# A change to a kernel

A Trainium2 kernel in raw Bass. Each change is traced through the code before it is run; then its result is given, and at the end why.

## The inputs

From the reference program:

~~~python
D_MODEL = 1024
BATCH = 1
SEQ = 256
DEPTH = 2
GRID_W = 64
CTX_LEN = 256
N_MIXERS = 3
N_POOL_LAYERS = len(range(0, DEPTH, N_MIXERS))
N_DIFF_LAYERS = len(range(1, DEPTH, N_MIXERS))
N_NAT_LAYERS = len(range(2, DEPTH, N_MIXERS))
D_FF = ((8 * D_MODEL // 3 + 255) // 256) * 256
N_MOD = 9
POOL_WINDOWS = (2, 4, 8, 16)
POOL_GROUPS = len(POOL_WINDOWS)
POOL_GW = D_MODEL // POOL_GROUPS
DIFF_HEADS = 8
DIFF_HD = D_MODEL // DIFF_HEADS // 2
NAT_HEADS = 16
NAT_HD = D_MODEL // NAT_HEADS
NAT_WIN_ROWS = 8
NAT_WIN_COLS = 16
ROPE_THETA = 10000.0
Q_BLOCK = 128
NORM_EPS = 1e-6
HEAD_DIM = 64
N_A_LAYERS = DEPTH // 2
N_B_LAYERS = DEPTH - N_A_LAYERS
MEM_LEN = 256
MEM_HEADS = 4
MEM_W = MEM_HEADS * HEAD_DIM
RWKV_HEADS = (D_MODEL - MEM_W) // HEAD_DIM
RWKV_W = RWKV_HEADS * HEAD_DIM
DECAY_LORA = 64
AAA_LORA = 64
GATE_LORA = 128
RWKV_SHIFT_W = 3 * RWKV_W + DECAY_LORA + AAA_LORA + GATE_LORA
A_IN_W = RWKV_SHIFT_W + MEM_W
DIL_GROUP_HEADS = 4
BLOCK = 128
def setup_inputs(seed=0):
    out = dict(first_inputs(seed))
    for name, value in second_inputs(seed + 1).items():
        if name != "x":
            out[name + "_2"] = value
    return out
def setup_inputs(seed=0):
    import zlib
    import numpy as np
    out = dict(_drawn_inputs(seed))
    spreads = {}
    factors = {'ffn_pre_norm_2': 4.526,
     'mix_norm_2': 3.098,
     'ffn_post_norm_2': 5.571,
     'mem_norm_2': 8.0,
     'mem_q_norm_2': 8.0,
     'mem_k_norm_2': 8.0,
     'a_w_up_2': 4.593,
     'a_a0_2': 3.288,
     'a_kk_scale_2': 51.008,
     'a_k_a_2': 5.88,
     'a_lnx_g_2': 26.386,
     'a_lnx_b_2': 53.551,
     'b_q_norm_2': 8.0,
     'kv_norm_2': 8.0,
     'kv_k_norm_2': 8.0,
     'rel_bias_2': 12.093}
    for name, (base, spread) in spreads.items():
        noise = np.random.default_rng([zlib.crc32(name.encode()), seed]).standard_normal(out[name].shape)
        drawn = base * np.exp(spread * noise) if base else spread * noise
        out[name] = __import__('jax').numpy.asarray(drawn.astype(out[name].dtype))
    for name, factor in factors.items():
        out[name] = (out[name] * factor).astype(out[name].dtype)
    return out
~~~

## The kernel

This version passes the check below. Parts that the changes do not touch are left out, as marked.

~~~python
import math
from contextlib import ExitStack
import numpy as np
import concourse.bass as bass
from concourse import mybir
D = 1024
KT = D // 128
NX = 256
NTOK = 512
DFF = 2816
GROUPS = DFF // 256
CHUNK = 2048
# ... lines 13 to 130 left out
LATE = (5, 7)
# ... lines 132 to 142 left out
FIRST = {}
TILE0 = []
DONE = []
for _kind, _i, _tiles in STREAM:
    FIRST[_kind, _i] = len(DONE)
# ... lines 148 to 155 left out
BANKS = 4
# ... lines 157 to 161 left out
    def ffn(w_in, w_out):
        gate, up = cols(w_in[:, :DFF]), cols(w_in[:, DFF:])
        down = [w_out[r:r + 256].reshape(2, 128, D).transpose(1, 0, 2) for r in range(0, DFF, 256)]
        return gate, up, down
# ... lines 166 to 218 left out
def build(nc, W, ADA, CB, XT, MEMT, VEC, CST, PM, BT, REL, LAM, W0B, LORA, GUP, OUT, stop=None):
# ... lines 220 to 230 left out
    with ExitStack() as ctx:
        def sb(name, shape, dt=f32):
            return ctx.enter_context(nc.sbuf_tensor(name, shape, dt))
        def sem(name):
            return ctx.enter_context(nc.semaphore(name))
# ... lines 236 to 240 left out
        with nc.sbuf_tensor("hh", [128, KT, NTOK], f32r) as hh, nc.sbuf_tensor("hl", [128, KT, NTOK], f32r) as hl:
            pass
        with nc.sbuf_tensor("off_h", [128, SHIFT], f32), nc.sbuf_tensor("hh2", [128, KT, NTOK], f32r) as hh2, nc.sbuf_tensor("hl2", [128, KT, NTOK], f32r) as hl2:
            pass
        big = sb("big", [128, 2 * KT * NTOK + 64])
        with nc.sbuf_tensor("ah", [128, 2, NTOK], f32r) as ah, nc.sbuf_tensor("al", [128, 2, NTOK], f32r) as al:
            pass
        with nc.sbuf_tensor("off_a", [128, SHIFT], f32), nc.sbuf_tensor("ah2", [128, 2, NTOK], f32r) as ah2, nc.sbuf_tensor("al2", [128, 2, NTOK], f32r) as al2:
            pass
        hid = sb("hid", [128, 4 * NTOK + 64])
        wide, narrow = (hh, hl, ah, al), (hh2, hl2, ah2, al2)
# ... lines 252 to 259 left out
        rstd = sb("rstd", [128, NTOK])
# ... lines 261 to 263 left out
        ps_g = ctx.enter_context(nc.psum_tensor("ps_g", [128, 2, 512], f32))
        ps_u = ctx.enter_context(nc.psum_tensor("ps_u", [128, 2, 512], f32))
        ps_o = ctx.enter_context(nc.psum_tensor("ps_o", [128, 4, 512], f32))
# ... lines 267 to 269 left out
        def C(name, n=128):
            return cst[:, cat[name]:cat[name] + n]
        ident, ones, blk = C("ident"), C("ones"), C("blk")
        BANK = [ps_g[:, 0, :], ps_g[:, 1, :], ps_u[:, 0, :], ps_u[:, 1, :]]
# ... lines 274 to 278 left out
        o_free = sem("o_free")
# ... lines 280 to 293 left out
        me_sq, me_sum, me_std, me_inv, me_t, me_hi, me_ready = (sem(n) for n in (
# ... lines 295 to 318 left out
        ada_junk = cut(scr, 0, 2 * D, "p (v k) -> p v k", v=2)
        ada_w = cut(scr, 2 * D, ADA_SLOTS * D, "p (s k) -> p s k", k=D)
        ada_c = cst[:, cat["cos"]:cat["cos"] + 2 * D].rearrange("p (v k) -> p v k", v=2)
        mod_cols = mods[:].rearrange("p l t v -> p (l t v)")
        ROWS = [slice(row, row + 4) for row in ADA_ROWS]
# ... lines 324 to 331 left out
        mem_sq = [tsq[:, d * NTOK + NX:(d + 1) * NTOK] for d in range(KT)]
# ... lines 333 to 366 left out
        VAR = [BANK[0], BANK[3]]
        MEAN = [BANK[i % 2][:, NX * (i // 2):NX * (i // 2 + 1)] for i in range(4)] + [BANK[2].rearrange("p (i n) -> p i n", n=NX)]
        Y_SQ = [lower[:, 8:10, :], lower[:, 10:12, :], hid[:, 1024:1536].rearrange("p (i n) -> p i n", n=NX)]
        INV = [ps_o[:, 0, 0:256], ps_o[:, 1, 0:256], ps_o[:, 1, 256:512]]
        FREE = [ps_o[:, 3, :], ps_g[:, 0, :], ps_u[:, 0, :], ps_u[:, 1, :], ps_g[:, 1, :]]
        be = cut(hid, 1536, 256, "p (u n) -> p u n", u=2)
        ka = cut(hid, 1792, 256, "p (u n) -> p u n", u=2)
        rp = cut(rstd, 0, 256, "p (u n) -> p u n", u=2)
        st2 = cut(rstd, 256, 128, "p (c n) -> p c n", n=64)
# ... lines 376 to 378 left out
        bias = [cut(scr, at, 768, "p (g n) -> p g n", g=3) for at in (8192, 8960, 0, 768)]
        NB = len(bias)
# ... lines 381 to 384 left out
        SUBLN_BACK = [ps_g[:, 0, :], ps_g[:, 1, :], ps_u[:, 0, :], ps_u[:, 1, :]]
        subln_sums = [ps_o[:, 2, :], ps_u[:, 1, :]]
# ... lines 387 to 394 left out
        MEM_BANKS = [ps_o[:, 3:4, :], ps_u[:, 1:2, :], ps_o[:, 2:3, :]]
        A_BANKS, Z_BANKS, G_BANKS = [BANK[0], BANK[1], ps_o[:, 2, :]], [BANK[2], BANK[3], ps_o[:, 3, :]], [BANK[0], BANK[1], BANK[2]]
        HN_MEM = [ps_o[:, 3, :], BANK[3]]
        third = lambda banks, i: banks[i // 2][:, NX * (i % 2):NX * (i % 2 + 1)]
        def in_bank(t):
            return ps_o[:, (TILE0[FIRST["a_in", 0]] + t) % 2, 0:NX]
        def q_bank(t):
            return ps_o[:, (TILE0[FIRST["b_q", 0]] + t) % 2, 0:NX]
        def is_mem(g):
            return AT0[1] <= g < AT0[3]
        def att_scores(g):
            return MEM_BANKS[(g - AT0[1]) % 3] if is_mem(g) else ps_g if g % 2 == 0 else ps_u
        def att_flip(g, b, w=1):
            return MEM_BANKS[(g - AT0[1]) % 3][:, 0, 256 + 128 * b:256 + 128 * (b + w)] if is_mem(g) else ps_o[:, b // 4, b % 4 * 128:(b % 4 + w) * 128]
        def att_out(g):
            if is_mem(g):
                return MEM_BANKS[(g - AT0[1]) % 3][:, 0, 0:128]
            return ps_o[:, 1, 128 * (g % 2):128 * (g % 2) + 128] if g < DIFF_UNITS else ps_o[:, 2 + g % 2, 0:128]
        gate_scaled = tsq[:, 2048:3072].rearrange("p (j n) -> p j n", j=2)[:, :, 0:NX]
        def late_group(f):
            return LATE.index(f) * GROUPS
        def late_bank(f):
            return ps_o[:, TILE0[FIRST["ffn", f]] % BANKS, 0:NX]
        def pool_bank(u):
            return (ps_u[:, 0, :], ps_u[:, 1, :], ps_g[:, 1, :])[u % 3].rearrange("p (b e) -> p b e", b=2)
        two = lambda v: v.rearrange("p (u n) -> p u n", u=2)
        HEADS = lambda h: (h // 2, slice(64 * (h % 2), 64 * (h % 2) + 64))
        def att_diff(g0):
            units = []
            for h in range(DIFF_HEADS):
                for tt in range(2):
                    t = slice(tt * 128, (tt + 1) * 128)
                    units.append(dict(
                        scores=[((slice(0, 128), j, slice(0, 512)), q_d[64 * j:64 * j + 64, h, t], k_d[64 * j:64 * j + 64, h, :])
                                for j in range(2)], width=512, subs=2, nb=4, rows=slice(0, 128),
                        v=[v_d[:, b, h * 128:(h + 1) * 128] for b in range(4)], y=y_all[:, h, t], bias=None))
            return units
        def att_mem(l):
            units = []
            for h in range(4):
                k, r = HEADS(h)
                for tt in range(2):
                    t = slice(tt * 128, (tt + 1) * 128)
                    units.append(dict(
                        scores=[((slice(0, 128), 0, slice(0, 256)), mem_q[l][r, k, t], mem_k[r, k, :])], width=256, subs=1, nb=2,
                        rows=r, v=[mem_v[:, b, h * 64:(h + 1) * 64] for b in range(2)],
                        y=y_all[r, (6 if l == 0 else 2) + k, t], bias=None))
            return units
        def att_dil():
            units = []
            for j in range(4):
                for tt in range(2):
# ... lines 447 to 453 left out
                    units.append(dict(scores=sc_, width=768, subs=1, nb=6, rows=r, v=v, y=y_all[r, k, t], bias=(j, tt)))
# ... lines 455 to 460 left out
        QKV_T0 = TILE0[FIRST["qkv", 0]]
# ... lines 462 to 464 left out
        def qkv_bank(i):
            T = QKV_T0 + i
            return ps_o[:, T % BANKS if i < 4 else 2 + T % 2, :]
# ... lines 468 to 486 left out
        def _(sp):
# ... lines 488 to 496 left out
            for d in range(0, KT, 2):
                sp.wait_ge(o_free, freed(TILE0[-1] + d + 2))
# ... lines 499 to 501 left out
        def _(pool):
# ... lines 503 to 508 left out
            def ada_load(b, slot, i=None, per=0):
                at = (b - ADA_B0) * 128
                rows = ADA[at:at + 128, :] if i is None else ADA[ds(i * (per * 128) + at, 128), :]
                pool.dma_start(ada_w[:, slot, :], rows).then_inc(ad_here[slot], 16)
# ... lines 513 to 535 left out
            pool.wait_ge(o_free, freed(TILE0[FIRST["ffn", 3]]))
# ... lines 537 to 540 left out
            pool.wait_ge(o_free, freed(TILE0[FIRST["ffn", 5]]))
# ... lines 542 to 546 left out
            for u, unit in enumerate(ATT[3]):
                j, tt = unit["bias"]
                if u >= NB:
                    pool.wait_ge(at_m, DIL0 + u - NB + 1)
                pool.dma_start(bias[u % NB], bass.AP(bias_rows, j * 512 + tt * 128, [[1, 128], [2048, 3], [1, 256]])).then_inc(at_b[u % NB], 16)
# ... lines 552 to 554 left out
        def _(act):
            hh, hl, ah, al = wide
# ... lines 557 to 560 left out
                act.wait_ge(act_seq, st["seq"])
            def split_hi(n, i=None, step=1, per=SLOTS):
                if n >= PADDED:
                    return
                off = 0 if i is None else i
                act.wait_ge(w_here[n % SLOTS], off * (16 * per // SLOTS) + 16 * (n // SLOTS + 1))
                if n >= SLOTS:
                    act.wait_ge(mm_done, off * step + DONE[n - SLOTS])
                nc.scalar.activation(whi[:, n % SLOTS, :], wraw[:, n % SLOTS, :], ACT.Copy).then_inc(w_hi, 1)
# ... lines 570 to 576 stand in the diff
                    act.wait_ge(h_ready, st["h"])
                if not again:
# ... lines 579 to 584 stand in the diff
                        memory_out(memory, 0)
                    act.wait_ge(nm_sum, k + 1)
                    by_half = N == NTOK and then is None
                    if by_half:
                        nc.scalar.activation(rstd[:, HALVES[0]], ps_g[:, 0, HALVES[0]], ACT.Sqrt, bias=C("eps", 1), scale=1.0 / D).then_inc(nm_std0, 1)
                    rest = HALVES[1] if by_half else slice(0, N)
                    nc.scalar.activation(rstd[:, rest], ps_g[:, 0, rest], ACT.Sqrt, bias=C("eps", 1), scale=1.0 / D).then_inc(nm_std, 1)
                if memory is not None:
                    memory_out(memory, 1)
                if n and mode == "split":
                    act.wait_ge(mm_done, DONE[n - 1])
                if part is not None:
                    act.wait_ge(ad_col, (1, 3, 5, 6)[part])
                units = [(d, j) for d in rows for j in range(N // NX)]
                if N == NTOK and then is None:
                    units.sort(key=lambda unit: unit[1])
                for d, j in units:
                    st["t"] += 1
                    if mode == "final":
                        continue
                    act.wait_ge(nm_t, st["t"])
                    src_t = tsq[:, d * NTOK + j * NX:d * NTOK + (j + 1) * NX]
                    dst = hh[:, d, o + j * NX:o + (j + 1) * NX]
                    if B is None:
                        nc.scalar.activation(dst, src_t, ACT.Copy).then_inc(nm_hi, 1)
                    else:
                        nc.scalar.activation(dst, src_t, ACT.Identity, bias=B(d, j)).then_inc(nm_hi, 1)
                    st["h"] += 1
                    if then is not None:
                        then(2 * d + j)
                    if memory is not None and d % 4 == 3:
                        memory_out(memory, 2 + d // 4)
                while st["late"]:
                    split_hi(st["late"].pop())
            def late_norm(f, g, ready, read, o):
# ... lines 620 to 622 left out
                nc.scalar.activation(cols[:, 61:62], C("eps", 1), ACT.Sqrt)
                act.wait_ge(mm_done, DONE[read])
                for d in range(KT):
                    ready(act, d)
                    nc.scalar.activation(hh[:, d, o:o + NX], x[:, d, 0:NX], ACT.Identity, scale=g(d)).then_inc(nm_hi, 1)
                    nc.scalar.activation(tsq[:, d * NTOK:d * NTOK + NX], x[:, d, 0:NX], ACT.Square).then_inc(nm_sq, 1)
                st["h"] += KT
                while st["late"]:
                    split_hi(st["late"].pop())
                act.wait_ge(nm_sum, k + 1)
                nc.scalar.activation(rstd[:, 0:NX], late_bank(f), ACT.Sqrt, bias=C("eps", 1), scale=1.0 / D).then_inc(nm_std, 1)
            def after(n):
                return lambda eng, d: eng.wait_ge(o_free, freed(TILE0[n] - KT + d + 1))
            def memory_squares(l):
                act.wait_ge(m_in, 16 * (l + 1))
                for d in range(KT):
                    nc.scalar.activation(mem_sq[d], mem_x[:, d, :], ACT.Square).then_inc(me_sq, 1)
            def memory_std(l):
                act.wait_ge(me_sum, l + 1)
                nc.scalar.activation(rstd[:, NX:NTOK], ps_u[:, 0, 0:NX], ACT.Sqrt, bias=C("eps", 1), scale=1.0 / D).then_inc(me_std, 1)
            def memory_hi(l):
                if l:
                    act.wait_ge(mm_done, DONE[FIRST["ffn", 6] - 1])
                for d in range(KT):
                    act.wait_ge(me_t, l * KT + d + 1)
                    nc.scalar.activation(hh[:, d, MEM_HALF[l]], mem_t[d], ACT.Copy).then_inc(me_hi, 1)
            def memory_out(l, q):
                n = FIRST["memkv", l]
                act.wait_ge(mm_done, DONE[n - 1] + q + 1)
                src = ps_o[:, (TILE0[n] + q) % BANKS, 0:NX]
                dst = mem_k[:, q, :] if q < 2 else mem_v[:, q - 2, :]
                nc.scalar.activation(dst, src, ACT.Copy).then_inc(o_free, 1)
            def ffn(f, N, then=None):
                n0, g0 = FIRST["ffn", f], f * GROUPS
                sg = tsq[:, 0:1024].rearrange("p (j n) -> p j n", j=2)
                tmp = tsq[:, 1024:2048].rearrange("p (j n) -> p j n", j=2)
                def silu(done, group, scaled):
                    if group is not None:
                        act.wait_ge(u_mul, group)
                    if f in LATE:
                        act.wait_ge(g_scaled, scaled)
                    else:
                        act.wait_ge(mm_done, done)
                    src = gate_scaled if f in LATE else ps_g[:, :, 0:N]
                    nc.scalar.activation(sg[:, :, 0:N], src, ACT.Silu).then_inc(g_act, 1)
                def hidden(group):
                    act.wait_ge(u_mul, group + 1)
                    nc.scalar.activation(ah[:, :, 0:N], tmp[:, :, 0:N], ACT.Copy).then_inc(a_hi, 1)
                per, step, _, _, n_down, n_last = ffn_pass(f)
                if f == 0:
                    act.wait_ge(cb_in, 16)
                    nc.scalar.activation(ada_c, ada_c, ACT.Silu).then_inc(ad_c, 1)
                lg = late_group(f) if f in LATE else 0
                silu(DONE[n0], g0 or None, lg + 1)
                split_hi(n0 + 3)
                split_hi(n0 + 4)
                hidden(g0)
                if then is not None:
                    then()
                with act.Fori(0, GROUPS - 1) as i:
                    if f not in LATE:
                        split_hi(n0 + 5, i, step, per)
                    silu(i * step + DONE[n0 + 2], i + (g0 + 1), i + (lg + 2))
                    if f in LATE:
                        split_hi(n0 + 5, i, step, per)
                    split_hi(n0 + 6, i, step, per)
                    act.wait_ge(mm_done, i * step + DONE[n_down])
                    hidden(i + (g0 + 1))
                    split_hi(n0 + 7, i, step, per)
                st["late"].append(n_last + SLOTS)
                act.wait_ge(a_ready, g0 + GROUPS)
# ... lines 694 to 697 left out
            def mod(l, a):
                return lambda d, j: mods[:, l, 24 * a + d, j:j + 1]
            def head_norm():
                st["hn"] += 1
                act.wait_ge(hn_sum, st["hn"])
                nc.scalar.activation(head_rows, BANK[3][0:16, 0:NX], ACT.Sqrt, bias=C("eps", 1)[0:16], scale=1.0 / 64).then_inc(hn_std, 1)
            def split_y(src, nt, width=NX):
                nc.scalar.activation(hh[:, 0:nt, 0:width], src, ACT.Copy).then_inc(y_hi, 1)
            def attention(a):
# ... lines 707 to 717 left out
                def exp(u):
# ... lines 719 to 724 left out
                    for j in range(unit["subs"]):
                        src = bank[:, j, 0:w] if unit["bias"] is None else probs[g % 2][:, 0:w]
                        ins = nc.scalar.activation(probs[g % 2][:, j * w:(j + 1) * w], src, ACT.Exp, bias=cols[:, 4 * (g % 2) + j:4 * (g % 2) + j + 1],
# ... lines 728 to 730 left out
            def subln_root(part):
                act.wait_ge(sl_sum, part + 1)
                nc.scalar.activation(subln_rows[part], subln_sums[part][32:40, 0:NX], ACT.Sqrt, bias=C("eps", 1)[32:40], scale=1.0 / 128).then_inc(sl_std, 1)
# ... lines 734 to 736 left out
            def recurrent_in():
                exp, copy = attention(1)
                n0 = FIRST["a_in", 0]
                for t, i in enumerate(A_IN):
                    act.wait_ge(mm_done, DONE[n0 - 1] + t + 1)
                    if i >= 20:
                        nc.scalar.activation(mem_q[0][:, t, :], in_bank(t), ACT.Copy).then_inc(o_free, 1)
                    else:
# ... lines 745 to 748 left out
                        nc.scalar.activation(proj[:, i, 1:257], in_bank(t), ACT.Identity, scale=stay[:, i:i + 1]).then_inc(o_free, 1)
# ... lines 750 to 753 left out
                    if t == 9:
                        act.wait_ge(rw["ss"], 1)
                        nc.scalar.activation(head_rows, BANK[2][0:16, 0:NX], ACT.Sqrt).then_inc(rw["std"], 1)
# ... lines 757 to 760 left out
                    if t == 11:
                        act.wait_ge(rw["a_mm"], 1)
                        for j in range(RT):
                            nc.scalar.activation(aa[:, j, :], third(A_BANKS, j), ACT.Sigmoid, bias=V("a_a0_2", j)).then_inc(rw["a_act"], 1)
# ... lines 765 to 783 left out
            def dilated_in():
# ... lines 785 to 791 left out
                def root(out):
                    st["hn"] += 1
                    act.wait_ge(hn_sum, st["hn"])
                    nc.scalar.activation(head_rows, BANK[2][0:16, 0:NX], ACT.Sqrt, bias=C("eps", 1)[0:16], scale=1.0 / 64).then_inc(hn_std, 1)
                for t, i in enumerate(B_Q):
                    act.wait_ge(mm_done, DONE[n - 1] + t + 1)
                    nc.scalar.activation(q_g[:, i, :] if i < 6 else mem_q[1][:, i - 6, :], q_bank(t), ACT.Copy).then_inc(o_free, 1)
                    if t == 2:
                        root(0)
                        nc.scalar.activation(cols[:, 61:62], C("eps", 1), ACT.Exp)
# ... lines 802 to 824 left out
            def diff_attention():
                exp, copy = attention(0)
                n = FIRST["qkv", 0]
                for i in range(len(QKV)):
# ... lines 829 to 832 left out
                    if slot is not None:
# ... lines 834 to 863 left out
            norm(lambda d: x[:, d, :], NTOK, mod(0, 0), "split", x_here, FIRST["ffn", 0], part=0, squared=True)
# ... lines 865 to 873 left out
            norm(lambda d: x[:, d, :], NTOK, mod(0, 1), "split", after(FIRST["pool", 0]), FIRST["pool", 0], part=1, then=pool_between)
            for u in range(4, 8):
                pool_copy(u)
            chunks("pool", 0, late=1)
            norm(lambda d: x[:, d, :], NTOK, mod(0, 2), "split", after(FIRST["ffn", 1]), FIRST["ffn", 1])
            ffn(1, NTOK)
            norm(lambda d: x[:, d, :], NTOK, mod(1, 0), "split", after(FIRST["ffn", 2]), FIRST["ffn", 2], part=2)
            ffn(2, NTOK)
            norm(lambda d: x[:, d, :], NTOK, mod(1, 1), "split", after(FIRST["qkv", 0]), FIRST["qkv", 0], part=3, early=True)
            act.wait_ge(lam_sum, 1)
            nc.scalar.activation(cols[:, 58:60], cols[:, 56:58], ACT.Exp).then_inc(lam_exp, 1)
# ... lines 885 to 898 stand in the diff
            c0 = math.exp(-0.5)
            quarters = "p (m n) -> p m n"
            def decays(i):
                act.wait_ge(rw["cum"], i + 1)
                if i:
                    act.wait_ge(rw["feat"], i)
                cum = FREE[1].rearrange("p (u e n) -> p u e n", u=2, e=2)
                nc.scalar.activation(dinc.rearrange("p (u n) -> p u n", u=2), cum[:, :, 0, :], ACT.Exp, scale=-c0)
                nc.scalar.activation(dexc.rearrange("p (u n) -> p u n", u=2), cum[:, :, 1, :], ACT.Exp, scale=-c0)
                nc.scalar.activation(dinv.rearrange("p (u n) -> p u n", u=2), cum[:, :, 0, :], ACT.Exp, scale=c0).then_inc(rw["dec"], 1)
# ... lines 909 to 928 left out
            def head_std(part):
                act.wait_ge(rw["var"], part + 1)
                nc.scalar.activation(head_rows, VAR[part][0:16, 0:NX], ACT.Sqrt, bias=C("lnx_eps", 1)[0:16], scale=1.0 / 64).then_inc(rw["vstd"], 1)
# ... lines 932 to 953 left out
            late_norm(5, lambda d: V("ffn_post_norm_2", d), after(FIRST["ffn", 5]), FIRST["a_out", 0] - 1, NX)
            ffn(5, NX)
            memory_squares(1)
            norm(lambda d: x[:, d, :], NX, None, "split", after(FIRST["kv", 0]), FIRST["kv", 0])
            memory_std(1)
            n = FIRST["kv", 0]
            for c in range(6):
                split_hi(n + c + SLOTS)
                if c in (0, 1):
                    norm(lambda d: x[:, d, :], NX, None, "split", None, FIRST["kv", 0], again=True, o=NX, rows=range(4 * c, 4 * c + 4))
                if c == 3:
                    head_norm()
            nc.scalar.activation(cols[:, 61:62], C("eps", 1), ACT.Silu)
            memory_hi(1)
            ffn(6, NX)
            norm(lambda d: x[:, d, :], NX, None, "split", after(FIRST["memkv", 1]), FIRST["memkv", 1], memory=1, o=NX)
# ... lines 970 to 973 left out
            late_norm(7, lambda d: V("ffn_post_norm_2", KT + d), after(FIRST["ffn", 7]), FIRST["b_out", 0] - 1, NX)
            ffn(7, NX)
        @block.vector
        def _(dve):
            hh, hl, ah, al = wide
# ... lines 979 to 984 left out
            def split_lo(n, i=None, per=SLOTS):
                if n >= PADDED:
                    return
                dve.wait_ge(w_hi, n + 1 if i is None else i * per + (n + 1))
                tt_(wlo[:, n % SLOTS, :], wraw[:, n % SLOTS, :], whi[:, n % SLOTS, :].bitcast(f32), sub).then_inc(w_lo, 1)
            def memory_factor(l):
                dve.wait_ge(me_std, l + 1)
                nc.vector.reciprocal(rstd[:, NX:NTOK], rstd[:, NX:NTOK]).then_inc(me_inv, 1)
            def memory_norm(l):
                dve.wait_ge(me_inv, l + 1)
                dve.wait_ge(h_ready, st["h"])
                for d in range(KT + 3):
                    if d < KT:
                        stt(mem_t[d], mem_x[:, d, :], V("mem_norm_2", KT * l + d), rstd[:, NX:NTOK], mult, mult).then_inc(me_t, 1)
                    if d >= 3:
                        dve.wait_ge(me_hi, l * KT + d - 2)
                        tt_(hl[:, d - 3, MEM_HALF[l]], mem_t[d - 3], hh[:, d - 3, MEM_HALF[l]].bitcast(f32), sub).then_inc(me_ready, 1)
            def norm(src, N, A, B, mode, part=None, again=False, early=False, lag=1, o=0, rows=range(KT)):
                k = st["k"] - again
                st["k"] += not again
                if early:
# ... lines 1006 to 1009 left out
                def factor(half):
                    dve.wait_ge(nm_std, k + 1)
                    nc.vector.reciprocal(rstd[:, half], rstd[:, half]).then_inc(nm_rstd, 1)
                if by_half:
                    st["wide"] += 1
                    dve.wait_ge(nm_std0, st["wide"])
                    nc.vector.reciprocal(rstd[:, HALVES[0]], rstd[:, HALVES[0]]).then_inc(nm_rstd0, 1)
# ... lines 1017 to 1027 left out
                def scaled(d, j):
# ... lines 1029 to 1032 left out
                    stt(dst, src(d)[:, HALVES[j]], A(d, j), rstd[:, HALVES[j]], mult, mult).then_inc(nm_t, 1)
                    st["t"] += 1
                def rest(d, j):
# ... lines 1036 to 1041 left out
                    if B is None:
                        tt_(hl[:, d, at], t, up, sub).then_inc(h_ready, 1)
                    else:
                        stt(hl[:, d, at], t, B(d, j), up, add, sub).then_inc(h_ready, 1)
# ... lines 1046 to 1054 left out
            def late_low(g, d, o):
# ... lines 1056 to 1058 left out
                stt(hl[:, d, o:o + NX], x[:, d, 0:NX], g(d, 0), hh[:, d, o:o + NX].bitcast(f32), mult, sub).then_inc(h_ready, 1)
            def late_norm(g, first, o):
# ... lines 1061 to 1067 left out
                nc.vector.reciprocal(rstd[:, 0:NX], rstd[:, 0:NX]).then_inc(nm_rstd, 1)
# ... lines 1069 to 1073 left out
            def residual(src, d, N, gate):
                for j in range(N // NX):
                    ins = stt(x[:, d, HALVES[j]], src[:, HALVES[j]], gate(d, j), x[:, d, HALVES[j]], mult, add)
                ins.then_inc(o_free, 1)
            def ffn(f, N, gate, then=None):
# ... lines 1079 to 1091 left out
                def product(group, done, late, last=True):
# ... lines 1093 to 1098 left out
                    tt_(tmp[:, :, 0:N], sg[:, :, 0:N], ps_u[:, :, 0:N], mult).then_inc(u_mul, 1)
                def hidden(group):
                    dve.wait_ge(a_hi, group + 1)
                    tt_(al[:, :, 0:N], tmp[:, :, 0:N], ah[:, :, 0:N].bitcast(f32), sub).then_inc(a_ready, 1)
# ... lines 1103 to 1145 left out
            def ada_block(b, slot, here, i=None, per=0):
                n, off = b - ADA_B0, 0 if i is None else i * per
                dve.wait_ge(ad_here[slot], here if i is None else i * 16 + here)
# ... lines 1149 to 1156 left out
            def ada_out(n, c):
                rows = ada_rows[ROWS[c % 3], 256 * (c // 3):256 * (c // 3 + 1)]
                dve.wait_ge(mm_done, DONE[n])
                nc.vector.tensor_copy(rows, ps_o[0:4, TILE0[n] % BANKS, 0:256]).then_inc(o_free, 1)
# ... lines 1161 to 1214 left out
            def head_squares(*bufs):
                st["hn"] += 1
                dve.wait_ge(o_free, freed(st["tiles"]))
# ... lines 1218 to 1242 left out
            def rest_y(src, nt, width=NX):
                st["y"] += 1
                dve.wait_ge(y_hi, st["y"])
                tt_(hl[:, 0:nt, 0:width], src, hh[:, 0:nt, 0:width].bitcast(f32), sub).then_inc(y_ready, 1)
            def attention(a):
# ... lines 1248 to 1281 left out
                def result(u):
                    g, unit = AT0[a] + u, U[u]
                    dve.wait_ge(at_o, g + 1)
                    nc.vector.tensor_copy(unit["y"], att_out(g)[unit["rows"]]).then_inc(at_y, 1)
                return maximum, normalise, result
            def rope(r, kind, c, src):
# ... lines 1288 to 1290 left out
                tt_(t, src.rearrange("p (a n) -> p a n", a=2), C("sin", 512).rearrange("p (a n) -> p a n", a=2), mult).then_inc(o_free, 1)
                link(tt_(z, z, C("cos", 512).rearrange("p (a n) -> p a n", a=2), mult))
                tt_(z, z, t, add).then_inc(ro_done, 1)
            def diff_attention():
                maximum, normalise, result = attention(0)
                n, r = FIRST["qkv", 0], 0
                for i, (kind, c, j) in enumerate(QKV):
                    dve.wait_ge(mm_done, QKV_D0 + i + 1)
                    src = qkv_bank(i)
                    if kind == "q":
                        ts_(q_d[:, 2 * c + j, :], src[:, 0:NX], 0.125, None, mult).then_inc(o_free, 1)
                    elif kind == "k":
                        nc.vector.tensor_copy(k_d[:, 2 * c + j, :], src).then_inc(o_free, 1)
                    elif kind == "v":
                        nc.vector.tensor_copy(v_d[:, j, 256 * c:256 * (c + 1)], src[:, 0:256]).then_inc(o_free, 1)
                    else:
                        if r == 0:
                            dve.wait_ge(c_late, 16)
                        rope(r, kind, c, src)
                        r += 1
                    slot = qkv_slot(i)
                    if slot is not None:
# ... lines 1313 to 1362 left out
            def subln_lo(b):
                st["y"] += 1
                dve.wait_ge(y_hi, st["y"])
                tt_(hl[:, 2 * b:2 * b + 2, 0:NX], y_all[:, 2 * b:2 * b + 2, :], hh[:, 2 * b:2 * b + 2, 0:NX].bitcast(f32), sub).then_inc(y_ready, 1)
# ... lines 1367 to 1378 left out
            dve.sem_inc(o_free, BANKS)
# ... lines 1380 to 1387 left out
            norm(xs_, NTOK, A_mod(0, 0), B_mod(0, 0), "split", part=0)
            ffn(0, NTOK, gate(0, 0))
            norm(xs_, NTOK, A_mod(0, 1), B_mod(0, 1), "split", part=1, lag=3)
            chunks_out("pool", 0, add_to_x(NTOK, gate(0, 1), 8), late=1)
            norm(xs_, NTOK, A_mod(0, 2), B_mod(0, 2), "split")
            ffn(1, NTOK, gate(0, 2))
            norm(xs_, NTOK, A_mod(1, 0), B_mod(1, 0), "split", part=2)
            ffn(2, NTOK, gate(1, 0))
            norm(xs_, NTOK, A_mod(1, 1), B_mod(1, 1), "split", part=3, early=True)
            dve.wait_ge(lam_in, 16)
            for j in range(2):
                link(tt_(lamb[:, 128 * j:128 * j + 64], lamb[:, 128 * j:128 * j + 64], lamb[:, 128 * j + 64:128 * j + 128], mult))
            nc.vector.reduce_sum(cols[:, 56:58], lamb[:].rearrange("p (j n) -> p j n", j=2)[:, :, 0:64], AX.X).then_inc(lam_sum, 1)
            dve.wait_ge(lam_exp, 1)
            link(tt_(lam_col, cols[:, 59:60], cols[:, 58:59], sub))
            link(ts_(lam_col, lam_col, -LAM_INIT, None, add))
            link(ts_(subln_gain, V("diff_subln_g"), 1.0 - LAM_INIT, None, mult))
            diff_attention()
# ... lines 1406 to 1417 stand in the diff
                    split_lo(n + SLOTS)
            norm(xs_, NX, gain("mix_norm_2", 0), None, "split", early=True)
            memory_chunks(0)
            dve.wait_ge(h_ready, st["h"])
            link(ts_(stay[:], V("a_shift_mu_2", 0, 20), -1.0, 1.0, mult, add))
            nc.vector.memset(moved[:, :, 0:1], 0.0).then_inc(rw["move"], 1)
            link(ts_(qgain, vec[:, vat["mem_q_norm_2"]:vat["mem_q_norm_2"] + 3], 0.125, None, mult))
            mem_heads = (mem_q[0], qgain[:, 0:1]), (mem_k, V("mem_k_norm_2", 0))
            in_pairs = "p (i n) -> p i n"
            def recurrent_step(t):
                if t == 2:
                    st["tiles"] = TILE0[FIRST["a_in", 0]] + 2
# ... lines 1430 to 1484 left out
            for t, i in enumerate(A_IN):
# ... lines 1486 to 1489 left out
                if t >= 2:
                    dve.wait_ge(o_free, freed(TILE0[n0] + t + 1))
# ... lines 1492 to 1501 left out
            masks = C("lp_mask").rearrange("p (e n) -> p e n", e=2)
# ... lines 1503 to 1506 left out
            def start_transposed(i):
                dve.wait_ge(rw["lpm"], 2 * i + 2)
                link(tt_(tit[i % 2], lp[i % 2][:, :, 0, :], over(C("m1t", CH), 4), mult))
                tt_(tit[i % 2], tit[i % 2], over(C("ident64", CH), 4), add).then_inc(rw["tit"], 1)
            def start_inverse(i):
                dve.wait_ge(rw["tib"], i + 1)
                for q, bank in enumerate((FREE[1], FREE[3])):
                    ins = tt_(ti[:, 2 * q:2 * q + 2, :], bank[:, 0:128].rearrange(by_unit, m=2), over(C("m1", CH), 2), mult)
                link(ins)
                tt_(ti, ti, over(C("ident64", CH), 4), add).then_inc(rw["lmask"], 1)
            def mask_p(i, l):
                dve.wait_ge(rw["p"], 5 * i + l + 1)
                tt_(pp, INV[0].rearrange(by_unit, m=4), over(C(f"m{2 << l}", CH), 4), mult).then_inc(rw["pm"], 1)
# ... lines 1520 to 1525 left out
            def readout(i):
                dve.wait_ge(rw["rp"], i + 1)
                by_chunk = "p u (c n) -> p u c n"
                tt_(rp.rearrange(by_chunk, c=2), ar[i % 2][:, :, 1, :].rearrange(by_chunk, c=2),
                    ps_o[:, 2:4, 0:128].rearrange("p c (u n) -> p u c n", u=2), add).then_inc(rw["rps"], 1)
            def transitions(i):
                dve.wait_ge(rw["gz"], i + 1)
                nc.vector.tensor_copy(y_all[:, i, :].rearrange("p (u c n) -> p c u n", u=2, c=2),
                                      ps_u[:, :, 384:512].rearrange("p c (u n) -> p c u n", u=2)).then_inc(rw["y_in"], 1)
# ... lines 1535 to 1576 left out
            def y_low(b):
                st["y"] += 1
                dve.wait_ge(y_hi, st["y"])
                tt_(hl[:, 2 * b:2 * b + 2, 0:NX], y_all[:, 2 * b:2 * b + 2, :], hh[:, 2 * b:2 * b + 2, 0:NX].bitcast(f32), sub).then_inc(y_ready, 1)
# ... lines 1581 to 1676 left out
            for g in range(3):
                tt_(rowb[:, 512 * g:512 * (g + 1)], BANK[1 + g][0:4, :], bt[0:4, 1536 + 512 * g:2048 + 512 * g], add).then_inc(bi_sb, 1)
            norm(xs_, NX, gain("kv_norm_2"), None, "split")
            def take_kv(c, q, tile):
                if c < 3:
                    nc.vector.tensor_copy(k_g[:, 2 * c + q, :], tile[:, 0:NX]).then_inc(o_free, 1)
                else:
                    nc.vector.tensor_copy(v_g[:, q, 256 * (c - 3):256 * (c - 2)], tile[:, 0:256]).then_inc(o_free, 1)
# ... lines 1685 to 1701 left out
            def dilated_in():
# ... lines 1703 to 1714 left out
                dve.wait_ge(o_free, freed(B0))
                tt_(squares[:, 0:2, :], mem_k, mem_k, mult)
                dve.wait_ge(o_free, freed(B0 + 2))
# ... lines 1718 to 1727 left out
                dve.wait_ge(o_free, freed(B0 + 5))
# ... lines 1729 to 1731 left out
                dve.wait_ge(o_free, freed(B0 + 8))
# ... lines 1733 to 1740 left out
            def dilated_out():
# ... lines 1742 to 1744 left out
                def low(k):
                    st["y"] += 1
                    dve.wait_ge(y_hi, st["y"])
                    tt_(hl[:, k, 0:NX], y_all[:, k, :], hh[:, k, 0:NX].bitcast(f32), sub).then_inc(y_ready, 1)
# ... lines 1749 to 1782 left out
        def _(pe):
            hh, hl, ah, al = wide
            st = {"k": 0, "h": 0, "hn": 0, "y": 0, "sums": 0}
            mm = nc.tensor.matmul
            def chunk(n, i=None, per=SLOTS):
                pe.wait_ge(w_lo, n + 1 if i is None else i * per + (n + 1))
# ... lines 1789 to 1795 left out
            def keep_clock(n, bank):
                for _ in range(n):
                    mm(bank, ones, cst[:, 0:bank.shape[-1]], start=True, stop=True)
# ... lines 1799 to 1806 left out
            def norm(N, split=True, part=None, again=False, idle=None):
                idle = idle if idle is not None else 4 if N == NTOK else 3
                if again:
                    st["h"] += KT * (N // NX)
                    return
                sum_squares(N, KT)
                if part is not None:
                    ada_turn()
                if idle:
                    keep_clock(idle if part is None else 3, BANK[3])
                st["k"], st["sums"] = st["k"] + 1, 0
                if split:
                    st["h"] += KT * (N // NX)
# ... lines 1820 to 1822 left out
            def late_sums(f):
                pe.wait_ge(o_free, TILE0[FIRST["ffn", f]] + 1)
# ... lines 1825 to 1828 left out
            def tile(n, q):
                T = TILE0[n] + q
                pe.wait_ge(o_free, T + 1)
# ... lines 1832 to 1847 left out
            def project_first(n, N, of=None, count=2):
                ready = split_input(of or N)
# ... lines 1850 to 1866 left out
            def ffn(f, N, o=0):
                n0, g0 = FIRST["ffn", f], f * GROUPS
                per, _, tiles, n_up, n_down, n_last = ffn_pass(f)
                ready = split_input(N)
# ... lines 1871 to 1891 left out
                def down(n, T, group, i=None, last=False):
                    w = weights(chunk(n, i, per), D)
                    pe.wait_ge(a_ready, group + 1)
                    for d in range(KT):
                        pe.wait_ge(o_free, T + (d + 1))
# ... lines 1897 to 1913 left out
            def ada(n):
                w = weights(chunk(n), 256)
                pe.wait_ge(o_free, TILE0[n] + 1)
# ... lines 1917 to 1921 left out
            def ada_turn():
                pe.wait_ge(o_free, freed(TILE0[ADA_FIRST]))
# ... lines 1924 to 1943 left out
            def attention(a):
# ... lines 1945 to 1963 left out
                def values(u):
                    g, unit = AT0[a] + u, U[u]
                    pe.wait_ge(at_c, g + 1)
                    if g < DIFF_UNITS:
                        pe.wait_ge(o_free, freed(QKV_T0 + QKV_V[u // 4] + 1))
# ... lines 1969 to 1977 left out
            def dilated_in():
                scores, flip, values = attention(2)
                n = FIRST["b_q", 0]
                def half(t, h):
                    w, c = weights(chunk(n + t // 2), 256), slice(t % 2 * 128, t % 2 * 128 + 128)
                    if h == 0:
                        pe.wait_ge(o_free, TILE0[n] + t + 3)
# ... lines 1985 to 2000 left out
                ready, w = split_input(NX), weights(chunk(n), 256)
                for j in range(2):
                    pe.wait_ge(o_free, TILE0[n] + j + 3)
# ... lines 2004 to 2064 left out
            def diff_first():
                n = FIRST["qkv", 0]
                ready = split_input(NTOK)
                w = [weights(chunk(n + b), 256) for b in range(2)]
                for i in range(4):
                    pe.wait_ge(o_free, QKV_T0 + i + 1)
# ... lines 2071 to 2078 left out
            def diff_tile(i, w):
                kind, c, j = QKV[i]
                out, s = qkv_bank(i), slice(j * 128, (j + 1) * 128)
                pe.wait_ge(o_free, QKV_T0 + i + 3)
                if kind[:4] == "rope":
                    made = QKV.index(("q", c, 1) if kind == "rope q" else ("k", c, 1))
                    pe.wait_ge(o_free, freed(QKV_T0 + made + 1))
                    mm(out.rearrange("p (a n) -> p a n", a=2), C("perm"), rope_input(kind, c), start=True, stop=True).then_inc(mm_done, 1)
                    return
                for k in range(KT):
                    if kind == "v":
                        ins = mm3(out[:, 0:256], (hh[:, k, s], hl[:, k, s]), (w[0][:, k, :], w[1][:, k, :]), k == 0, k == KT - 1)
                    else:
                        N = NX if kind == "q" else NTOK
                        ins = mm3(out[:, 0:N], (w[0][:, k, s], w[1][:, k, s]), (hh[:, k, 0:N], hl[:, k, 0:N]), k == 0, k == KT - 1)
                ins.then_inc(mm_done, 1)
            def diff_attention():
# ... lines 2096 to 2121 left out
                pe.wait_ge(o_free, freed(QKV_T0 + len(QKV)))
# ... lines 2123 to 2127 left out
                keep_clock(1, ps_o[:, 3, :])
                flip(14)
                values(14)
                keep_clock(1, ps_o[:, 3, :])
# ... lines 2132 to 2135 left out
            def subln_sum(part, h0, h1):
# ... lines 2137 to 2140 left out
                for h in range(h0, h1):
                    ins = mm(subln_sums[part][0:40, 0:NX], C("sel8", 47)[:, 7 - h:47 - h], squares_at(h, h + 1), start=h == h0, stop=h == h1 - 1)
                ins.then_inc(sl_sum, 1)
            def subln_back(part, h0, h1):
# ... lines 2145 to 2147 left out
                for h in range(h0, h1):
                    ins = mm(SUBLN_BACK[h // 2][:, NX * (h % 2):NX * (h % 2 + 1)], C("spread", 1024)[32:40, 128 * h:128 * (h + 1)], subln_rows[part], start=True, stop=True)
                    if h % 2:
                        ins.then_inc(sl_back, 1)
            def diff_out():
# ... lines 2153 to 2158 left out
                for j in range(2):
                    c = slice(128 * j, 128 * (j + 1))
                    for k in range(6):
                        mm3(out[j], (w[0][:, k, c], w[1][:, k, c]), (hh[:, k, 0:NX], hl[:, k, 0:NX]), k == 0, False)
                subln_back(1, 6, 8)
                y_split()
                for j in range(2):
                    c = slice(128 * j, 128 * (j + 1))
                    for k in range(6, KT):
                        ins = mm3(out[j], (w[0][:, k, c], w[1][:, k, c]), (hh[:, k, 0:NX], hl[:, k, 0:NX]), False, k == KT - 1)
# ... lines 2169 to 2178 left out
            norm(NTOK, part=0)
            ffn(0, NTOK)
            norm(NTOK, idle=7)
# ... lines 2182 to 2184 left out
            def pool_project(u):
# ... lines 2186 to 2188 left out
                for b in range(2):
                    t = slice(s * NX + b * 128, s * NX + (b + 1) * 128)
                    for k in (2 * g, 2 * g + 1):
                        if b == 0:
                            pe.wait_ge(h_ready, pool_h0 + 2 * k + s + 1)
                        ins = mm3(pool_bank(u)[:, b, :], (hh[:, k, t], hl[:, k, t]), (w[0][:, k, :], w[1][:, k, :]), k % 2 == 0, k % 2 == 1)
# ... lines 2195 to 2210 left out
                if u < 5:
                    pool_project(u + 3)
                if u % 2:
                    sum_squares(NTOK, u - LAG)
            norm(NTOK)
            ffn(1, NTOK)
            norm(NTOK)
            ffn(2, NTOK)
# ... lines 2219 to 2232 stand in the diff
                t0 = MEM_HALF[l].start
# ... lines 2234 to 2241 stand in the diff
            def row_sums(out, src, done):
                for i in range(RT):
                    ins = mm(out[0:16, 0:NX], C("sel", 32)[:, 16 - 2 * i:32 - 2 * i], src(i), start=i == 0, stop=i == RT - 1)
                ins.then_inc(done, 1)
            def rows_back(banks, done):
                for i in range(RT):
                    ins = mm(third(banks, i), C("spread", 1024)[0:16, 128 * i:128 * (i + 1)], head_rows, start=True, stop=True)
                    if i % 2:
                        ins.then_inc(done, 1)
            def recurrent_first():
                n = FIRST["a_in", 0]
                ready, w = split_input(NX), weights(chunk(n), 256)
                for j in range(2):
                    pe.wait_ge(o_free, TILE0[n] + j + 3)
                for k in range(KT):
                    ready(k)
                    for j in range(2):
                        c = slice(j * 128, (j + 1) * 128)
                        ins = mm3(in_bank(j), (w[0][:, k, c], w[1][:, k, c]), (hh[:, k, 0:NX], hl[:, k, 0:NX]), k == 0, k == KT - 1)
                        if k == KT - 1:
                            ins.then_inc(mm_done, 1)
            def recurrent_tile(t):
                n, j = FIRST["a_in", 0], t % 2
                w, c = weights(chunk(n + t // 2), 256), slice(j * 128, (j + 1) * 128)
                pe.wait_ge(o_free, TILE0[n] + t + 3)
                for k in range(KT):
                    ins = mm3(in_bank(t), (w[0][:, k, c], w[1][:, k, c]), (hh[:, k, 0:NX], hl[:, k, 0:NX]), k == 0, k == KT - 1)
                ins.then_inc(mm_done, 1)
            def recurrent_step(t):
                if t == 3:
                    head_sums(4, idle=0)
                if t == 5:
                    head_spread(4, HN_MEM)
                if t == 9:
                    pe.wait_ge(rw["sq"], 1)
                    row_sums(BANK[2], lambda i: kk_sq[:, i, :], rw["ss"])
# ... lines 2278 to 2309 left out
            def decay_sums(i):
                for u in range(2):
                    ins = mm(FREE[1][:, 256 * u:256 * u + 256], zs[u][i // 2][:, 128 * (i % 2):128 * (i % 2 + 1)], C("cum", 256), start=True, stop=True)
# ... lines 2313 to 2331 left out
            def to_tokens(i):
# ... lines 2333 to 2335 left out
                for e, src in enumerate((two(v_[:, i, :]), be, ka, ar[i % 2][:, :, 0, :])):
                    for u in range(2):
                        at = (e % 2) * 256 + u * 128
                        ins = nc.tensor.transpose(FREE[1 + 3 * (e // 2)][:, at:at + 128], src[:, u, :], ident)
# ... lines 2340 to 2480 left out
            pe.wait_ge(o_free, freed(TILE0[FIRST_AFTER["a_in", 0]]))
# ... lines 2482 to 2606 left out
~~~

## The check

Each version is built for the chip and then run in the instruction-level simulator with its race detector on. The run must end, and the outputs must be finite and agree with the reference within bounds. A version can fail by a data race, a semaphore race, a deadlock, NaN or inf, wrong values, a read of memory that it has not written, or a refusal by the build. The simulator fills memory that was never written with NaN and refuses most reads of bytes that still belong to an earlier tile. The race detector takes semaphore waits and drains, with what follows from them, as order. Queue order serves between TensorE's matmuls and transposes, except in the row-tile case below; on another engine it does not order a compute instruction's write after an earlier compute instruction's read, whatever the distance. It also counts as data races, when nothing orders them, two engines on one PSUM bank and 32-partition quadrant, reads included; two matmuls from different row tiles of one tiling mode into one bank and quadrant; and two Pool instructions in which different Q7 cores both read or both write the same 16 partitions, the cores being counted from each operand's start partition. A wait on an engine's compute instruction covers its earlier compute instructions. Most reads of SBUF or PSUM bytes last written under another tensor's name are refused, padding included.

## Change 1, to the kernel above

~~~diff
--- before.py
+++ after.py
@@ -570,7 +570,7 @@
             def square(src, N, ready, d):
                 ready(act, d)
                 nc.scalar.activation(tsq[:, d * NTOK:d * NTOK + N], src(d)[:, 0:N], ACT.Square).then_inc(nm_sq, 1)
-            def norm(src, N, B, mode, ready, n, part=None, squared=False, again=False, memory=None, early=False, then=None, o=0, rows=range(KT)):
+            def norm(src, N, B, mode, ready, n, part=None, squared=False, again=False, memory=None, early=False, then=None, o=0, rows=range(KT), between=None):
                 k = st["k"]
                 st["k"] += not again
                 if st["h"]:
@@ -579,6 +579,8 @@
                     nc.scalar.activation(cols[:, 61:62], C("eps", 1), ACT.Sqrt)
                     for d in range(0 if not squared else KT, KT):
                         square(src, N, ready, d)
+                        if d == 0 and between is not None:
+                            between()
                     if memory is not None or early:
                         split_hi(st["late"].pop())
                     if memory is not None:
@@ -885,14 +887,13 @@
             diff_attention()
             chunks("wo", 0, late=1)
             hh, hl, ah, al = narrow
-            norm(lambda d: x[:, d, :], NX, mod(1, 2), "split", after(FIRST["ffn", 3]), FIRST["ffn", 3])
+            norm(lambda d: x[:, d, :], NX, mod(1, 2), "split", after(FIRST["ffn", 3]), FIRST["ffn", 3], between=lambda: memory_squares(0))
+            memory_std(0)
+            memory_hi(0)
             ffn(3, NX)
-            memory_squares(0)
             norm(lambda d: x[:, d, :], NX, None, "final", after(FIRST["ffn", 4]), FIRST["ffn", 4])
-            memory_std(0)
             t_final = st["t"]
             norm(lambda d: x[:, d, :], NX, None, "split", lambda eng, d: eng.wait_ge(nm_t, t_final), FIRST["ffn", 4])
-            memory_hi(0)
             ffn(4, NX)
             norm(lambda d: x[:, d, :], NX, None, "split", after(FIRST["memkv", 0]), FIRST["memkv", 0], memory=0)
             chunks("memkv", 0)
@@ -1406,12 +1407,12 @@
             chunks_out("wo", 0, add_to_x(NX, gate(1, 1), 2), late=1)
             hh, hl, ah, al = narrow
             norm(xs_, NX, A_mod(1, 2), B_mod(1, 2), "split")
+            memory_factor(0)
+            memory_norm(0)
             ffn(3, NX, gate(1, 2))
             norm(xs_, NX, gain("final_g"), None, "final")
-            memory_factor(0)
             dve.wait_ge(nm_t, st["t"])
             norm(xs_, NX, gain("ffn_pre_norm_2", 0), None, "split")
-            memory_norm(0)
             ffn(4, NX, half)
             def memory_chunks(l):
                 for n in range(FIRST["memkv", l], FIRST_AFTER["memkv", l]):
@@ -2219,14 +2220,16 @@
             norm(NTOK)
             diff_attention()
             diff_out()
-            hh, hl, ah, al = narrow
-            norm(NX)
-            ffn(3, NX)
             def memory_sums(l):
                 pe.wait_ge(me_sq, KT * (l + 1))
                 for d in range(KT):
                     ins = mm(ps_u[:, 0, 0:NX], ones, mem_sq[d], start=d == 0, stop=d == KT - 1)
                 ins.then_inc(me_sum, 1)
+            hh, hl, ah, al = narrow
+            norm(NX, idle=0)
+            memory_sums(0)
+            keep_clock(2, BANK[3])
+            ffn(3, NX)
             def memory_kv(l):
                 pe.wait_ge(me_ready, KT * (l + 1))
                 n = FIRST["memkv", l]
@@ -2234,8 +2237,7 @@
                 project(n, NX, t0=t0, then=lambda j: norm(NX, idle=0) if j == 0 else None)
                 project_tokens(n + 1, NX, t0=t0)
                 pe.wait_ge(o_free, freed(TILE0[n + 2]))
-            norm(NX, False, idle=0)
-            memory_sums(0)
+            norm(NX, False)
             norm(NX)
             ffn(4, NX)
             memory_kv(0)
~~~

### Trace

1. Hunks in order.
 - ACT `norm` gains `between`, run after square d=0.
 - ACT: `memory_squares(0)` moves into the norm of ffn 3 (`mem_sq` in tsq, me_sq). `memory_std(0)` (reads `ps_u[:, 0, 0:NX]`, writes `rstd[:, NX:NTOK]`, me_std) and `memory_hi(0)` (hh2 `MEM_HALF[0]`, me_hi) move ahead of `ffn(3, NX)`.
 - DVE: `memory_factor(0)` and `memory_norm(0)` move ahead of `ffn(3)`.
 - PE: `memory_sums` is defined earlier and runs after `norm(NX, idle=0)`. `keep_clock(2, BANK[3])` follows, then `ffn(3)`. The later norm gets its default idle=3, and the later sums are removed.

2. tsq. `mem_sq[d]` is columns 512d+256 to 512d+511. The norm squares with N=256 write 512d to 512d+255. ffn(3) slices `sg[:, :, 0:N]` and `tmp[:, :, 0:N]`, which are 0:256, 512:768, 1024:1280 and 1536:1792. All are disjoint from the memory halves. Before the first memory square, ACT passes `ready(act, 0)`, an o_free wait on wo's first residual, so earlier subln readers are behind it. The placement of `mem_t` is left out.

3. Does `memory_squares(0)` block on its load? It waits m_in ≥ 16. The load's issue is left out. Pool prints a wait for `freed(TILE0[FIRST["ffn", 3]])`, meaning all wo residuals. Those need PE wo tiles and DVE, not the new ACT squares, and the late chunk split belongs to ffn 3. No printed cycle arises.

4. Semaphore counts. me_sq reaches 8 and PE waits 8. me_sum, me_std and me_inv each reach 1. me_t is waited at d+1 and me_hi at d-2, with DVE three ahead. DVE issues me_t 1 to 4 before waiting me_hi ≥ 1, and ACT needs me_t ≥ 1 for that. The chain ends. `memory_norm` waits h_ready at the DVE norm's own total, already issued.

5. hh and hl. `narrow` is bound before these calls on ACT, DVE and PE, so the names agree. The memory norm for l=0 uses o=0, while l=1 uses o=NX, suggesting `MEM_HALF[0]` is columns 256:512. ffn(3) with NX reads 0:256. The definition is left out.

6. PSUM bank ps_u 0. PE writes it in `memory_sums(0)` and increments me_sum. ACT then waits `me_sum, l + 1` and reads `ps_u[:, 0, 0:NX]` for the Sqrt. Which PE write comes next? `keep_clock(2, BANK[3])` goes to `ps_u[:, 1, :]`, another bank. Then ffn(3) writes gate into ps_g and up into ps_u, as `silu` reads ps_g and DVE's `product` reads `ps_u[:, :, 0:N]`.

7. What orders up of group 0 after the ACT read? Chunk order: `silu(DONE[n0])` makes n0 the gate, and the loop's `DONE[n0 + 2]` makes n0+2 the next gate, so n0+1 is the first up. ACT's ffn starts splitting at n0+3 after DONE[n0], matching three slots, so n0 to n0+2 are split earlier. The latest of them is st["late"], popped at the norm's end, ahead of `memory_std(0)`. Hence w_lo for n0+1 does not follow the Sqrt.

8. h_ready then. PE's `split_input` waits for the norm's eight low parts. These follow nm_hi increments that ACT issues before `memory_std(0)`. The DVE norm does not wait on me_std; only `memory_factor(0)` does, afterwards. PE waits for me_ready only in `memory_kv`. a_ready guards the down projection, and g_act of the first group comes after the gate but serves the second gate, already past the first up. A u_mul wait for the first up could only count ffn 2's products. Lines 1871 to 1891 are left out, but no printed semaphore incremented between memory_std and the first up is one that this matmul naturally waits for.

9. Did the old place have an edge? There `memory_std(0)` preceded the squares of the next norm, and PE's `sum_squares` of that norm consumed nm_sq issued after the Sqrt. ps_u was written later, so that edge closed it. The move puts the Sqrt after all of ffn 3's squares, and the edge is gone.

10. rstd. The Sqrt writes 256:512, while the NX norm uses 0:256. DVE's reciprocal waits me_std. Later NX norms leave the upper half alone, and memory_norm has consumed it. This closes.

11. The later `norm(NX, False)` runs three clock matmuls in BANK[3]. DVE's last product must have read ps_u 1, and the residual-gated squares follow that product. Closed through nm_sq.

12. Weighing: steps 6 to 8 leave ACT's read of ps_u bank 0 and PE's first up matmul of ffn 3 in the same bank and quadrants unordered. The Trainium skill's PSUM page says different engines in one bank × quadrant collide unless a semaphore guards them. The gate's duration makes an actual overlap unlikely, but a long gap is no order. The forecast is a data race, subject to the omitted PE waits.

Verdict before the run: it fails with a data race (chance of passing: 27 in 100).

### Result

The version failed with a data race.

~~~text
PsumBankConflict: PSUM bank conflict (core 0): Activation READ(ps_u) and the earlier PE WRITE(ps_u) both use PSUM bank 2, partitions 0-31, and nothing orders them: the earlier instruction is PE instruction #6637 and engine Activation is only synchronized with PE instructions through #6590.
Prior Instruction I-8617 :  PE Matmult out=[dt.float32@ps_u_set:[[1024, 128], [1, 256]]] in=[dt.float32r@hh2_set+1536:[[4096, 128], [1, 256]], dt.float32r@whi_set+768:[[6144, 128], [1, 128]]] start_tensor_calc=False stop_tensor_calc=False tile_size=(128, 128) tile_position=(0, 0) 
Current Instruction I-1033 : ACT Activation wait:S[me_sum]>=1 out=[dt.float32@rstd_set+256:[[512, 128], [1, 256]]] in=[dt.float32@ps_u_set:[[1024, 128], [1, 256]], dt.float32@cst_set+518:[[3543, 128], [1, 1]], 0.0009765625, 0] func=ActivationFunctionType.Sqrt  update:S[me_std]++1
~~~

## Trying a fix

Steps 6 to 9 found it: PE #6637 writes `ps_u[:, 0, 0:256]` (bank 2) in ffn 3; Activation, synchronized only through #6590, reads it for `me_std`. The write came earlier, against step 12's "unlikely". PE must wait for `me_std`; before `ffn(3, NX)` every up matmul is covered.

~~~diff
--- before.py
+++ after.py
@@ -2230,4 +2230,5 @@
             memory_sums(0)
             keep_clock(2, BANK[3])
+            pe.wait_ge(me_std, 1)
             ffn(3, NX)
             def memory_kv(l):
~~~

The first increment of `me_std` completes with the Sqrt, so all of ffn 3 on PE follows its read of bank 2; the second comes later from the same engine. No deadlock shows: the Sqrt needs `me_sum`, already issued, and norm steps that use no ffn 3 matmul. The remaining risk is a fault that the first hid, chiefly the left-out placement of `mem_t` and `MEM_HALF`. A pass is likely. Chance of passing: 85 in 100.

The patched version passed the check.

The run shows that putting ffn 3 on PE after the Sqrt is enough for the check; since the wait covers all of ffn 3, it does not single out the one pair. The patched version was not run on a chip. The patch cures the fault, with more order than needed: the gate matmuls of ffn 3 also wait for the Sqrt, so that overlap is given up. A narrower place is ahead of the first up matmul inside PE's `ffn`, in left-out lines.

## Why change 1 failed

The rule is the check's and also the Trainium skill's PSUM page: two engines on one bank and quadrant need a semaphore. In the passing kernel the Sqrt stood before the next split norm's squares, and PE's sums over those squares (their wait is left out) came before `ffn(4, NX)`. On a chip an overlap raises an error and can spoil the read.

The trace in hindsight. The forecast was right. Steps 6 to 8 decided it, and the message confirms their conclusion; steps 7 and 8 leaned on left-out PE lines for chunk order and waits. Step 12's "The gate's duration makes an actual overlap unlikely" was a guess and likely false: the message calls the PE write the earlier one. If #6590 is the last sum, waits are not numbered and `mm3` is three matmuls, a gate done first takes 2·8·3 = 48 after two clock matmuls. The named up matmul is only 47 later, reading `hh2_set+1536` (k = 3). Gate and up interleaved by k, both gate tiles before the up tiles, give 2 + 36 + 6 + 3 = 47 if the product of the two high parts is the third matmul of `mm3`, whose lines are left out. Step 5's doubt is partly settled: that matmul reads columns 0:256 of hh2.

To carry over. When a PSUM sum and its reader move, find the accesses of that bank and quadrant by other engines on both sides of them, reads included, and the waits, direct or through other engines, that order each one. Here the missing one was between the reader and the next TensorE write. Inputs made before the reader on its own engine give no such order.
